# A change to a kernel

A Trainium2 kernel in Tile. Each change is traced through the code before it is run; then its result is given, and at the end why.

## The inputs

From the reference program:

~~~python
D_MODEL = 1024
BATCH = 1
SEQ = 1024
DEPTH = 2
CHUNK = 64
Q_BLOCK = 128
N_MIXERS = 4
HEAD_DIM = 64
GW = D_MODEL // N_MIXERS
HG = GW // HEAD_DIM
CG = GW // HG
DQ = HEAD_DIM // 2
RW_DECAY_RANK = 32
RW_A_RANK = 32
RW_GATE_RANK = 64
RW_GN_EPS = 64e-5
SG_CHUNK = 128
D_FF = 2816
FFN_CONV = 3
ROPE_THETA = 10000.0
EPS = 1e-6
NEG_INF = -1e30
A_SIZES = [GW, GW, GW, RW_DECAY_RANK, RW_A_RANK, RW_GATE_RANK]
B_SIZES = [GW, GW, GW]
C_SIZES = [GW, GW]
D_SIZES = [GW, GW, GW, HG]
GROUP_COLS = [sum(A_SIZES), sum(B_SIZES), sum(C_SIZES), sum(D_SIZES)]
N_IN = sum(GROUP_COLS)
kernel_name = 'hybrid_parallel_heads_streaming_encoder'
~~~

The reference program's inputs, by name, type and shape:

~~~text
x: float32 [1, 1024, 1024]
c: float32 [1, 1024]
ada_w: float32 [2, 1024, 6144]
ada_b: float32 [2, 6144]
norm1_g: float32 [2, 1024]
norm2_g: float32 [2, 1024]
w_in: float32 [2, 1024, 2948]
w_out: float32 [2, 1024, 1024]
rw_mu: float32 [2, 896]
rw_w0: float32 [2, 256]
rw_w_up: float32 [2, 32, 256]
rw_a0: float32 [2, 256]
rw_a_up: float32 [2, 32, 256]
rw_g_up: float32 [2, 64, 256]
rw_k_k: float32 [2, 256]
rw_k_a: float32 [2, 256]
rw_r_k: float32 [2, 4, 64]
rw_ln_g: float32 [2, 256]
rw_ln_b: float32 [2, 256]
df_lam_q1: float32 [2, 32]
df_lam_k1: float32 [2, 32]
df_lam_q2: float32 [2, 32]
df_lam_k2: float32 [2, 32]
df_q_g: float32 [2, 32]
df_k_g: float32 [2, 32]
df_sub_g: float32 [2, 64]
sg_w: float32 [2, 4, 128, 128]
sg_b: float32 [2, 4, 128]
sg_ln_g: float32 [2, 256]
sg_ln_b: float32 [2, 256]
fx_q_g: float32 [2, 64]
fx_k_g: float32 [2, 64]
fx_f_b: float32 [2, 4]
ffn_up: float32 [2, 1024, 5632]
ffn_conv: float32 [2, 3, 5632]
ffn_conv_b: float32 [2, 5632]
ffn_down: float32 [2, 2816, 1024]
~~~

## The kernel

This version passes the check below. Parts that the changes do not touch are left out, as marked.

~~~python
import math
from contextlib import ExitStack
import numpy as np
import concourse.bass as bass
import concourse.tile as tile
from concourse import mybir
F32 = mybir.dt.float32
F32R = mybir.dt.float32r
BF16 = mybir.dt.bfloat16
I32 = mybir.dt.int32
AF = mybir.ActivationFunctionType
ALU = mybir.AluOpType
AX = mybir.AxisListType
D = 1024
S = 1024
L = 2
FF = 2816
NFF = FF // 128
H = 512
GROUP = 4
CDEC = math.exp(-0.5)
RS_MAGIC = 0x5F3759DF + round(-13 / 27 * (1 << 23)) - (1 << 31)
_PC = {}
# ... lines 24 to 28 left out
NPC = _n
_BC = {}
# ... lines 31 to 35 left out
NBC = _n
_CS = {}
# ... lines 38 to 42 left out
NCS = _n
UA, UB, UD, UC = 7, 6, 6, 4
NU = UA + UB + UD + UC
# ... lines 46 to 48 left out
    def put(name, a):
        cs[:, _CS[name][0]:_CS[name][1]] = a
# ... lines 51 to 70 left out
class Kern:
    def __init__(self, tc, es, a):
        self.tc, self.nc, self.a = tc, tc.nc, a
        nc = tc.nc
        def pool(n, b, **k):
            return es.enter_context(tc.tile_pool(name=n, bufs=b, **k))
        PS = bass.MemoryType.PSUM
# ... lines 78 to 85 left out
        self.arena, self.cols, self.ncol = self.cst.tile([128, NCOL], F32, name="cst", tag="cst"), {}, 0
# ... lines 87 to 91 left out
    def page(self, pool, tag, shape, dt, name):
        n = math.prod(shape[1:])
        t = pool.tile([128, 512], dt, name=name, tag=tag)[0:shape[0], 0:n]
        ax = [f"a{j}" for j in range(len(shape) - 1)]
        return t if len(ax) == 1 else t.rearrange(f"p ({' '.join(ax)}) -> p {' '.join(ax)}", **dict(zip(ax, shape[1:])))
    def s2(self, shape, dt=F32, name="s2"):
        return self.page(self.p2, "s2", shape, dt, name)
    def sq(self, shape, dt=F32, name="sq"):
        return self.page(self.q2, "q2", shape, dt, name)
    def sa(self, shape, dt=F32, name="sa"):
        if self.second:
            return self.page(self.xp, "x", shape, dt, name)
        if A1P:
            return self.page(self.a1, "a1", shape, dt, name)
        return self.a1.tile(shape, dt, name=name, tag="a1")
    def sb(self, shape, dt=F32, name="sb"):
        if self.second:
            return self.page(self.mp, "m", shape, dt, name)
        return self.page(self.a2, "a2", shape, dt, name)
    def ssm(self, shape, name):
        return self.small(shape, name + ("2" if self.second else ""))
    def misca(self):
        return self.pa.tile([128, 512], F32, name="pa", tag="pa")
    def nnt(self, shape, dt=F32, name="nn"):
        return self.page(self.nn, "nn", shape, dt, name)
    def ntile(self, shape, dt=F32, name="nt"):
        return self.page(self.nt, "nt", shape, dt, name)
    def small(self, shape, name, dt=F32):
        if not SS:
            return self.sm.tile(shape, dt, name=name, tag=name)
        n = self.nsm[name] = self.nsm.get(name, -1) + 1
        return self.const(shape, f"{name} {n % NS}", dt)
    def normps(self):
        if NORMPS == "px":
            return self.misc()
        if NORMPS == "pa":
            return self.misca()
        if NORMPS == "pn":
            return self.pn.tile([128, H], F32, name="pn", tag="pn")
        return self.pm.tile([128, H], F32, name="pm", tag="pm")
    def misc(self):
        return self.px.tile([128, 512], F32, name="px", tag="px")
    def const(self, shape, name, dt=F32):
        if dt == F32R:
            return self.cst.tile(shape, dt, name=name, tag=name)
# ... lines 137 to 149 left out
    def mm(self, out, lhsT, rhs, start, stop, pos=None):
        kw = {} if pos is None else {"tile_position": pos}
        return self.nc.tensor.matmul(out, lhsT, rhs, start=start, stop=stop, **kw)
    def tt(self, out, a, b, op):
        self.nc.vector.tensor_tensor(out=out, in0=a, in1=b, op=op)
    def ts(self, out, a, s1, s2, op0, op1):
        self.nc.vector.tensor_scalar(out=out, in0=a, scalar1=s1, scalar2=s2, op0=op0, op1=op1)
    def stt(self, out, a, s, b, op0, op1):
        self.nc.vector.scalar_tensor_tensor(out=out, in0=a, scalar=s, in1=b, op0=op0, op1=op1)
    def act(self, out, in_, func, **k):
        self.nc.scalar.activation(out=out, in_=in_, func=func, **k)
# ... lines 161 to 176 left out
    def consts(self):
# ... lines 178 to 195 left out
        hr = self.cst.tile([128, 3 * 128 + 2 * NW * 1024], F32R, name="hr", tag="hr")
# ... lines 197 to 223 left out
    def load_x(self, hf, first=False):
        xs = []
        for k in range(8):
            t = self.xp.tile([128, H], F32, name="x", tag="x")
            self.nc.sync.dma_start(out=t, in_=self.x_src(hf, k, first))
            xs.append(t)
        return xs
    def x_src(self, hf, k, first):
        if first or hf not in self.xd:
            return self.a["xT"][k, :, hf * H:hf * H + H]
        return self.xd[hf][k]
    def store_x(self, hf, xs):
        if hf not in self.xd:
            self.xd[hf] = self.dr.tile([8, 128, H], F32, name=f"xd{hf}")
        for k in range(8):
            self.nc.sync.dma_start(out=self.xd[hf][k], in_=xs[k])
    def out_x(self, hf, xs):
        for k in range(8):
            self.nc.sync.dma_start(out=self.a["out"][k, :, hf * H:hf * H + H], in_=xs[k])
# ... lines 243 to 294 left out
    def ada(self, l, groups, pool, tag, apn=False):
        nc = self.nc
        for g in groups:
# ... lines 298 to 301 left out
            for kp in range(4):
                rs = []
                for kk in range(2):
                    r = pool.tile([128, 512], F32, name="ar", tag=tag)
                    nc.sync.dma_start(out=r, in_=self.a["ada"][l, g, kp][:, kk * 512:kk * 512 + 512])
                    rs.append(r)
                ps = (self.normps() if apn else self.pm.tile([128, H], F32, name="pm", tag="pm"))
# ... lines 309 to 317 left out
            ps = (self.normps() if apn else self.pm.tile([128, H], F32, name="pm", tag="pm"))
            self.mm(ps[:, 0:4], acc, self.ident[:, 0:128:32], True, True)
            self.adaout(l, g, ps)
    def adav(self, l, g, pool, tag, apn):
# ... lines 322 to 324 left out
        for kp in range(4):
            for kk in range(2):
                k = kp * 2 + kk
                r = pool.tile([128, 512], F32, name="ar", tag=tag)
# ... lines 329 to 341 left out
        ps = (self.normps() if apn else self.pm.tile([128, H], F32, name="pm", tag="pm"))
# ... lines 343 to 346 left out
    def adaout(self, l, g, ps):
        o = self.mod[l][:, g * 4:g * 4 + 4]
        self.tt(o, ps[:, 0:4], self.pc[l]["adab"][:, g * 4:g * 4 + 4], ALU.add)
        if g in (2, 3, 8, 9):
            i, j = g // 6, g % 2
            self.stt(self.sc[l][:, i * 8 + j * 4:i * 8 + j * 4 + 4], o, 1.0,
                     self.pc[l]["n1g" if i == 0 else "n2g"][:, j * 4:j * 4 + 4], ALU.add, ALU.mult)
    def norm(self, l, which, xs):
# ... lines 355 to 381 left out
        R = self.normps() if RPM else self.misc()
# ... lines 383 to 387 left out
        if RCP:
            r = self.nnt([128, H], name="R")
            self.nc.scalar.copy(out=r, in_=R)
            R = r
        hs = []
        for k in range(8):
            t = self.nnt([128, H], name="ht")
            self.stt(t, xs[k], scol[:, k:k + 1], R, ALU.mult, ALU.mult)
            h = self.hp.tile([128, H], F32R, name="hh", tag="h")
            lo = self.hp.tile([128, H], F32R, name="hl", tag="h")
# ... lines 398 to 401 left out
    def acc3(self, ps, wh, wl, a, first, last):
        ah, al = a
        i = self.mm(ps, wh, ah, first, False).ins
        if self.pacing:
            self.paced(i)
        self.mm(ps, wh, al, False, False)
        self.mm(ps, wl, ah, False, last)
    def paced(self, i):
        def dep(a, b, cls):
            self.tc.add_manual_dep(a, b.name, mybir.DependencyInfo(cls, mybir.DependencyReason.DATA), reason="pace of the main products")
        n = self.pace_n = self.pace_n + 1
        if len(self.pace) >= PACE:
            dep(i, self.pace[-PACE], mybir.DependencyClass.NoSync)
        if n % PSTEP == 0:
            m = self.nc.gpsimd.memset(self.pd[0:1, 0:1], 0.0).ins
            dep(m, i, mybir.DependencyClass.Sync)
            self.pace.append(m)
    def wload(self, src, nk, c=128):
        n = nk * c
        i = self.nw = (self.nw + 1) % NW
        h, lo = self.wh[i][:, 0:n], self.wl[i][:, 0:n]
        r = self.wr.tile([128, 1024], F32, name="wr", tag="wr")[:, 0:n]
        self.nc.sync.dma_start(out=r, in_=src)
        self.nc.scalar.copy(out=h, in_=r)
        self.tt(lo, r, h.bitcast(F32), ALU.subtract)
        return h.rearrange("p (k c) -> p k c", k=nk), lo.rearrange("p (k c) -> p k c", k=nk)
    def product(self, w, acts, m=128):
        wh, wl = w
        ps = self.pm.tile([128, H], F32, name="pm", tag="pm")
        n = len(acts)
        for k in range(n):
            self.acc3(ps[0:m, :], wh[:, k, :], wl[:, k, :], acts[k], k == 0, k == n - 1)
        return ps
    def product2(self, ws, acts):
        pss = [self.pm.tile([128, H], F32, name="pm", tag="pm") for _ in ws]
        n = len(acts)
        for k in range(n):
            for ps, (wh, wl) in zip(pss, ws):
                self.acc3(ps, wh[:, k, :], wl[:, k, :], acts[k], k == 0, k == n - 1)
        return pss
    def win(self, l, hf, hs, defer=False):
        nc = self.nc
        for g, n in (("A", UA), ("B", UB), ("D", UD), ("C", UC)):
            self.pT[l, hf, g] = self.dr.tile([n, 128, H], F32, name=f"p{g}_{l}_{hf}")
        def put(ps, g, u):
            t = self.ntile([128, H], name="pt")
            nc.scalar.copy(out=t, in_=ps)
            if g == "A" and hf == 0:
                nc.vector.tensor_copy(self.plast[:, l, u:u + 1], ps[:, H - 1:H])
            nc.sync.dma_start(out=self.pT[l, hf, g][u], in_=t)
# ... lines 452 to 458 left out
        for i, (g, u) in enumerate(units[:-2]):
            if P2 and i < 2:
                continue
            w = self.wload(self.a["win"][l, i], 8)
            put(self.product(w, hs), g, u)
            if g == "D" and u == 0:
                w = self.wload(self.a["wfl"][l], 8, 4)
                ps = self.product(w, hs, 4)
                self.forget(l, hf, ps)
            yield
        def last():
            ws = [self.wload(self.a["win"][l, i], 8) for i in (NU - 2, NU - 1)]
            for ps, (g, u) in zip(self.product2(ws, hs), units[-2:]):
                put(ps, g, u)
            yield
# ... lines 474 to 477 left out
    def forget(self, l, hf, ps):
# ... lines 479 to 488 left out
        F = self.ntile([4, H], name="fF")
# ... lines 490 to 492 left out
        fr = self.dr.tile([4, 9, H], F32, name=f"fr_{l}_{hf}")
# ... lines 494 to 508 left out
    def wout(self, l, hf, xs):
        nc = self.nc
        ys = []
        for k in range(8):
            r = self.ntile([128, H], name="yr")
            with self.tc.high_priority(offset=PO):
                nc.sync.dma_start(out=r, in_=self.yT[l, hf][k])
                h = self.hp.tile([128, H], F32R, name="yh", tag="h")
                lo = self.hp.tile([128, H], F32R, name="yl", tag="h")
# ... lines 518 to 521 left out
        def put(ps, d):
            self.stt(xs[d], ps, g1[:, d:d + 1], xs[d], ALU.mult, ALU.add)
# ... lines 524 to 530 left out
    def ffn(self, l, hf, hs, xs):
# ... lines 532 to 540 left out
        def conv(ps, i, s):
            y = self.ntile([128, H], name=f"y{s}")
            self.act(y, ps, AF.Identity, scale=cw[:, i, 2:3], bias=cb[:, i:i + 1])
            self.stt(y[:, 1:], ps[:, 0:H - 1], cw[:, i, 1:2], y[:, 1:], ALU.mult, ALU.add)
            self.stt(y[:, 2:], ps[:, 0:H - 2], cw[:, i, 0:1], y[:, 2:], ALU.mult, ALU.add)
            if hf:
                self.tt(y[:, 0:2], y[:, 0:2], self.hb[:, i, :], ALU.add)
            else:
                nc.vector.tensor_copy(self.uh[:, i, :], ps[:, H - 2:H])
            return y
        def gate(ya, yg):
            th = self.ntile([128, H], name="th")
            self.act(th, yg, AF.Tanh, scale=0.5)
            nc.gpsimd.tensor_tensor(out=ya, in0=ya, in1=yg, op=ALU.mult)
            self.stt(th, th, 1.0, ya, ALU.add, ALU.mult)
            mh = self.mp.tile([128, H], F32R, name="mh", tag="m")
            ml = self.mp.tile([128, H], F32R, name="ml", tag="m")
            nc.scalar.copy(out=mh, in_=th)
            (nc.gpsimd if MLP else nc.vector).tensor_tensor(out=ml, in0=th, in1=mh.bitcast(F32), op=ALU.subtract)
            return mh, ml
        def up(j):
            ws = [self.wload(self.a["up"][l, s * NFF + j], 8) for s in range(2)]
            if j == NFF - 1 or (P2 and j == 0):
                pa, pg = self.product2(ws, hs)
                ya, yg = conv(pa, j, 0), conv(pg, j + NFF, 1)
            else:
                ya = conv(self.product(ws[0], hs), j, 0)
                yg = conv(self.product(ws[1], hs), j + NFF, 1)
            ms[j] = gate(ya, yg)
            yield
            yield
        def down(js):
            n = len(js)
            for d in range(8):
                w = self.wload(self.a["down"][l, d, :, js[0] * 128:(js[0] + n) * 128], n)
                ps = self.product(w, [ms[j] for j in js])
                self.stt(xs[d], ps, g2[:, d:d + 1], xs[d], ALU.mult, ALU.add)
                yield
# ... lines 579 to 588 left out
    def store_y(self, l, hf, k, ps, pool=None):
        t = (pool or self.s2)([128, H], name="yst")
        self.nc.scalar.copy(out=t, in_=ps)
        self.nc.sync.dma_start(out=self.yT[l, hf][k], in_=t)
    def mixA(self, l, hf, b):
        nc = self.nc
        if hf == 0 and b == 0:
            for M in self.M:
                nc.gpsimd.memset(M, 0.0)
        lo = self.shifted(l, hf, b, 6, 1, "lora")[:, 0, :]
        self.act(lo[0:32, :], lo[0:32, :], AF.Tanh)
        self.act(lo[64:128, :], lo[64:128, :], AF.Tanh, scale=0.5)
        self.ts(lo[64:128, :], lo[64:128, :], 0.5, 0.5, ALU.mult, ALU.add)
        yield
        yield from self.piece(l, hf, b, lo)
# ... lines 604 to 621 left out
    def piece(self, l, hf, b, lo):
# ... lines 623 to 625 left out
        def four(t):
            return t.rearrange("p r (c t) -> p r c t", c=2)
        def flat(t):
            return t.rearrange("p a b -> p (a b)")
# ... lines 630 to 647 left out
        WC = self.ssm([128, 4], "WC")
# ... lines 649 to 655 left out
        RA = self.sb([128, 2, 4, 64], name="RA")
        KB = self.sb([128, 2, 4, 64], name="KB")
# ... lines 658 to 681 left out
        G = [self.sb([128, 4, 128], name=f"G{par}") for par in range(2)]
# ... lines 683 to 697 left out
        N, X, XB = self.inverse_load(G)
# ... lines 699 to 708 left out
        VS = self.sb([128, 2, 2, 128], name="VS")
# ... lines 710 to 723 left out
        Y = self.sa([128, 2, 128], name="Y")
# ... lines 725 to 730 left out
            def part(rows, r0, j):
                for hp, cc, ch in hps:
                    self.mm(ps[rows, ch], RA[:, hp, 2 * par + j, :], self.M[hp], True, False, (0, r0))
                    for p, h, hs, o in heads:
                        if p == hp:
                            self.mm(ps[rows, o], G[par][:, hp * 2 + h, rows], VS[:, hp, par, hs], False, h == 1, (0, r0))
# ... lines 737 to 775 left out
    def inverse_load(self, G):
        nc = self.nc
        NB = self.dr.tile([32, 16, 16], F32, name=f"NB{self.uid()}")
        XB = self.dr.tile([32, 16, 16], F32, name=f"XB{self.uid()}")
# ... lines 780 to 784 left out
        N = self.sa([128, 4 * 68], name="N")
        nc.sync.dma_start(out=N[:, 0:256], in_=NB.rearrange("b j t -> b (j t)").unsqueeze(1).to_broadcast([32, 4, 256]))
        X = self.ssm([128, 4, 16], "X")
        nc.vector.tensor_copy(X.rearrange("p i t -> p (i t)"), self.xinit)
        return N, X, XB
    def solve(self, N, X, XB):
        nc = self.nc
        T = self.sa([128, 256], name="T")
# ... lines 793 to 810 left out
    def inverse(self, G, XB):
        nc = self.nc
        D = self.sa([128, 4, 32], name="D")
# ... lines 814 to 822 left out
        DT = self.sa([128, 128], name="DT")
        nc.vector.transpose(out=DT, in_=D.rearrange("p i t -> p (i t)"))
        yield
        V = self.sa([128, 4, 32], name="V1")
# ... lines 827 to 838 left out
        XT = self.sa([128, 128], name="XT")
# ... lines 840 to 843 left out
        VT = self.sa([128, 4, 32], name="VT")
# ... lines 845 to 856 left out
    def uid(self):
        self._u = getattr(self, "_u", 0) + 1
        return self._u
    def prepare(self, l, hf, g, hd, finish):
# ... lines 861 to 863 left out
        self.qk[l, hf, g] = self.dr.tile([2, 512, H], F32, name=f"qk{g}_{l}_{hf}")
        self.vv[l, hf, g] = vd = self.dr.tile([128, 4, 2, 256], F32, name=f"v{g}_{l}_{hf}")
# ... lines 866 to 915 left out
    def values(self, l, hf, g, h):
        nc = self.nc
        if PVR:
            V = []
# ... lines 920 to 924 left out
        V = self.s2([128, 8, 64], name="V")
# ... lines 926 to 928 left out
    def scores(self, nk, pairs, maskR):
        out = []
        for n0 in range(0, nk, 512):
            n = min(512, nk - n0)
            S_ = self.pS.tile([128, 512], F32, name="S", tag="S")
            last = n0 + n == nk
            for i, (q, k) in enumerate(pairs):
                self.mm(S_[:, 0:n], q, k[n0 // 512][:, 0:n], i == 0, i == len(pairs) - 1 and not last)
            if last:
                self.mm(S_[:, n - 128:n], self.identR, maskR, False, True)
            out.append((S_, n))
        return out
# ... lines 941 to 987 left out
    def out_y(self, l, hf, k, y):
        ps = self.misc()
        for t in range(4):
            self.nc.tensor.transpose(ps[:, t * 128:t * 128 + 128], y[:, t, :], self.ident)
        self.store_y(l, hf, k, ps)
# ... lines 993 to 995 left out
        def rope(t, x):
            x4 = x.rearrange("p (a g d) -> p a g d", a=2, d=32)
            ra = self.sq([128, 2, 8, 32], name="ra")
            rb = self.sq([128, 2, 8, 32], name="rb")
            sb = self.rs_[:, t].unsqueeze(2).to_broadcast([128, 2, 8, 32])
            nc.gpsimd.tensor_tensor(out=rb[:, :, :, 0:16], in0=x4[:, :, :, 16:32], in1=sb[:, :, :, 0:16], op=ALU.mult)
            nc.gpsimd.tensor_tensor(out=rb[:, :, :, 16:32], in0=x4[:, :, :, 0:16], in1=sb[:, :, :, 16:32], op=ALU.mult)
            self.tt(ra, x4, self.rc_[:, t].unsqueeze(2).to_broadcast([128, 2, 8, 32]), ALU.mult)
            self.tt(ra, ra, rb, ALU.add)
            return ra.rearrange("p a g d -> p (a g d)")
        yield from self.prepare(l, hf, "B", 32, rope)
    def mixB(self, l, hf):
        nc = self.nc
        for h in range(4):
# ... lines 1010 to 1014 left out
                q = self.s2([128, H], F32R, name="qs")
                for j in range(4):
                    nc.sync.dma_start(out=q.bitcast(F32)[32 * j:32 * j + 32, :], in_=self.qk[l, hf, "B"][j % 2, r0:r0 + 32, :])
                ks = []
                for f in range(hf + 1):
                    k = self.s2([128, H], F32R, name="ks")
                    for j in range(4):
                        nc.sync.dma_start(out=k.bitcast(F32)[32 * j:32 * j + 32, :],
                                          in_=self.qk[l, f, "B"][j // 2, 256 + r0:288 + r0, :])
                    ks.append(k)
                st.append((q, ks))
            V = self.values(l, hf, "B", h)
            for t in range(4):
                nk = (hf * 4 + t + 1) * 128
                sm = self.small([128, 2], "smB")
                pp = []
                for i in range(2):
                    q, ks = st[i]
                    Ss = self.scores(nk, [(q[:, t * 128:t * 128 + 128], ks)], self.mBR)
                    pp.append(self.softmax(Ss, sm[:, i:i + 1]))
                rho = self.small([128, 1], "rho")
                nc.vector.reciprocal(out=rho, in_=sm[:, 1:2])
                self.stt(rho, rho, self.nlam, sm[:, 0:1], ALU.mult, ALU.mult)
                for (p, n), (p_, _) in zip(*pp):
                    self.stt(p[:, 0:n], p_[:, 0:n], rho, p[:, 0:n], ALU.mult, ALU.add)
                r1 = self.small([128, 1], "r1")
                nc.vector.reciprocal(out=r1, in_=sm[:, 0:1])
                yield
                self.weighted(pp[0], V, r1, y[:, t, h % 2, :])
                yield
            if h % 2:
                y8 = y.rearrange("p t h d -> p (t h) d")
                sq = self.s2([128, 8, 64], name="sqB")
                self.act(sq, y8, AF.Square)
                ss = self.small([128, 8], "ssB")
                nc.vector.tensor_reduce(out=ss, in_=sq, axis=AX.X, op=ALU.add)
                r = self.rsqrt(ss, 8, 1.0 / 64, 1e-6, "s")
                self.tt(y8, y8, r.unsqueeze(2).to_broadcast([128, 8, 64]), ALU.mult)
                self.tt(y8, y8, self.bc["dsg"].unsqueeze(1).to_broadcast([128, 8, 64]), ALU.mult)
                self.out_y(l, hf, 2 + h // 2, y.rearrange("p t h d -> p t (h d)"))
                yield
    def prepD(self, l, hf):
        def gains(t, x):
            x8 = x.rearrange("p (g d) -> p g d", d=64)
            for i, n in enumerate(("fqg", "fkg")):
                xv = x8[:, 4 * i:4 * i + 4, :]
                self.tt(xv, xv, self.bc[n].unsqueeze(1).to_broadcast([128, 4, 64]), ALU.mult)
            return x
        yield from self.prepare(l, hf, "D", 64, gains)
    def mixD(self, l, hf):
        nc = self.nc
        for h in range(4):
            if h % 2 == 0:
                y = self.s2([128, 4, 128], name="yD")
            r0 = h * 64
            q1 = self.s2([128, H], F32R, name="q1")
            q2 = self.s2([70, H], F32R, name="q2")
            qk = self.qk[l, hf, "D"]
            for j in range(2):
                nc.sync.dma_start(out=q1.bitcast(F32)[64 * j:64 * j + 64, :], in_=qk[j, r0:r0 + 64, :])
            nc.sync.dma_start(out=q2.bitcast(F32)[0:64, :], in_=qk[0, r0:r0 + 64, :])
            nc.sync.dma_start(out=q2.bitcast(F32)[64:70, :], in_=self.fr[l, hf][h, 0:6, :])
            k1s, k2s = [], []
            for f in range(hf + 1):
                qf = self.qk[l, f, "D"]
                k1 = self.s2([128, H], F32R, name="k1")
                k2 = self.s2([70, H], F32R, name="k2")
                for j in range(2):
                    nc.sync.dma_start(out=k1.bitcast(F32)[64 * j:64 * j + 64, :], in_=qf[0, 256 + r0:320 + r0, :])
                nc.sync.dma_start(out=k2.bitcast(F32)[0:64, :], in_=qf[1, 256 + r0:320 + r0, :])
                nc.sync.dma_start(out=k2.bitcast(F32)[64:70, :], in_=self.fr[l, f][h, 3:9, :])
                k1s.append(k1)
                k2s.append(k2)
            V = self.values(l, hf, "D", h)
            for t in range(4):
                nk = (hf * 4 + t + 1) * 128
                ts = slice(t * 128, t * 128 + 128)
                Ss = self.scores(nk, [(q1[:, ts], k1s), (q2[:, ts], k2s)], self.mDR)
                sm = self.small([128, 1], "smD")
                p = self.softmax(Ss, sm)
                nc.vector.reciprocal(out=sm, in_=sm)
                yield
                self.weighted(p, V, sm, y[:, t, (h % 2) * 64:(h % 2) * 64 + 64])
                yield
            if h % 2:
                self.out_y(l, hf, 6 + h // 2, y)
                yield
    def mixC(self, l, hf):
        nc = self.nc
        src = self.pT[l, hf, "C"]
        Us = [self.sq([128, 2, 256], name="U") for _ in range(2)]
        Vs = [self.sq([128, 2, 256], name="Vn") for _ in range(2)]
        for t in range(4):
            pt = self.sq([128, 4, 128], name="pc")
            nc.sync.dma_start(out=pt, in_=src[:, :, t * 128:t * 128 + 128].rearrange("u p t -> p u t"))
            ps = self.misc()
            for u in range(4):
                nc.tensor.transpose(ps[:, u * 128:u * 128 + 128], pt[:, u, :], self.ident)
            self.act(Us[t // 2][:, t % 2, :], ps[:, 0:256], AF.Gelu)
            self.act(Vs[t // 2][:, t % 2, :], ps[:, 256:512], AF.Gelu)
            yield
        mv = self.small([128, 4, 2], "cmv")
        for t in range(4):
            st = self.small([128, 6], "cst")
            nc.vector.bn_stats(out=st, in_=Vs[t // 2][:, t % 2, :])
            nc.vector.bn_aggr(out=mv[:, t, :], in_=st)
        var = self.small([128, 4], "cvar")
        nc.vector.tensor_copy(var, mv[:, :, 1])
        rs = self.rsqrt(var, 4, 1.0, 1e-6, "c")
        for t in range(4):
            v = Vs[t // 2][:, t % 2, :]
            self.ts(v, v, mv[:, t, 0:1], rs[:, t:t + 1], ALU.subtract, ALU.mult)
        for v in Vs:
            self.tt(v, v, self.bc["slng"].unsqueeze(1).to_broadcast([128, 2, 256]), ALU.mult)
            self.tt(v, v, self.bc["slnb"].unsqueeze(1).to_broadcast([128, 2, 256]), ALU.add)
        yield
        for i in range(2):
            ps = self.misc()
            o = ps.rearrange("p (g t d) -> p g t d", g=4, t=2)
            for g in range(4):
                self.mm(o[:, g], self.sgw[:, g, :], Vs[i][:, :, g * 64:g * 64 + 64], True, True)
            for g in range(4):
                u = Us[i][:, :, g * 64:g * 64 + 64]
                self.stt(u, o[:, g], self.pc[l]["sgb"][:, g:g + 1], u, ALU.add, ALU.mult)
            yield
        for k in range(2):
            ps = self.misc()
            for t in range(4):
                nc.tensor.transpose(ps[:, t * 128:t * 128 + 128], Us[t // 2][:, t % 2, k * 128:k * 128 + 128], self.ident)
            self.store_y(l, hf, 4 + k, ps, self.sq)
            yield
    def others(self, l, hf):
        pri = PRI[l * 2 + hf]
        if (l, hf) not in self.yT:
            self.yT[l, hf] = self.dr.tile([8, 128, H], F32, name=f"yT_{l}_{hf}")
        yield from self.ahead(self.prepB(l, hf), pri[1])
        if DEFER and l * 2 + hf:
            yield from weave(self.ahead(self.mixB(l, hf), pri[1]), self.ahead(self.prepD(l, hf), pri[2]), 34, WD)
            yield from weave(self.ahead(self.mixD(l, hf), pri[1]), self.ahead(self.mixC(l, hf), pri[2]), 34, WC)
            return
        yield from weave(self.ahead(self.mixB(l, hf), pri[1]), self.ahead(chain(self.prepD(l, hf), self.mixC(l, hf)), pri[2]), 34, WC)
        yield from self.ahead(self.mixD(l, hf), pri[1])
    def mixers(self, l, hf, others=None):
        others = others or self.others(l, hf)
        if (l, hf) not in self.yT:
            self.yT[l, hf] = self.dr.tile([8, 128, H], F32, name=f"yT_{l}_{hf}")
        def streams():
            if l == 0 and hf == 0:
                left = [self.mixA(l, hf, b) for b in range(4)]
                live = [left.pop(0), None]
                n = 0
                while left or any(live):
                    for i in range(2):
                        if live[i] is None and left and n >= OFF:
                            live[i] = left.pop(0)
                        if live[i] is None:
                            continue
                        self.second = i == 1
                        ok = next(live[i], 0) is None
                        self.second = False
                        if not ok:
                            live[i] = None
                    n += 1
                    yield
            else:
                for b in range(4):
                    yield from self.mixA(l, hf, b)
        return weave(self.ahead(streams(), PRI[l * 2 + hf][0]), others, STEPS_A if l or hf else STEPS_A // 2, STEPS_B)
    def ahead(self, g, n):
        while True:
            if n:
                with self.tc.high_priority(offset=n):
                    ok = next(g, 0) is None
            else:
                ok = next(g, 0) is None
            if not ok:
                return
            yield
STEPS_A, STEPS_B = 80, 90
OFF = 6
AHEAD = 3
NADA = 12
MLP = True
YLP = False
PVR = False
PACE, PSTEP = 2, 2
PACING = (1, 0, 0, 0)
PA = 5000
PM = False
PN, PO = 6000, 1
NCOL = 6728
PX = 5500
NPE = 2
DEFER, WD = True, 10
NODG = False
AP0 = False
R00, R0, R1 = 0, 0, 1
AP = "h"
AV = [[], []]
KD, KDS = 8, {5: (0, 2, 3, 5, 6), 6: (0, 1, 3, 4, 6, 7), 8: range(8), 4: (0, 2, 4, 6)}
EARLY, U0, M1, NX = 0, 24, 1, 0
NW = 3
SS, NS, A1P = True, 2, True
APN, AEV, AST = True, 2, 8
PW, PD = 12, 0
NORMPS, RCP, RPM = "pn", False, True
P2 = True
PRI = [(6000, 4000, 4000), (2000, 4000, 2000), (2000, 6000, 4000), (2000, 4000, 2500)]
WC = 16
POOLS = dict(cst=1, xp=8, wr=2, wp=3, hp=32, ar=4, mp=14, nt=8, nn=3, an=2, a1=9, a2=6, sm=2, p2=14, q2=6)
BANKS = dict(pm=2, pS=2, px=2, pa=1, pn=1)
def weave(a, b, na, nb):
    ia = ib = 0
    while a is not None or b is not None:
        if b is None or (a is not None and ia * nb <= ib * na):
            ia += 1
            if next(a, 0) == 0:
                a = None
        else:
            ib += 1
            if next(b, 0) == 0:
                b = None
        yield
def drain(g):
    for _ in g:
        pass
def side(g, n):
    for _ in range(n):
        if next(g, 0) == 0:
            return True
    return False
def beside(main, mix, units):
    total, done, i = STEPS_A + STEPS_B, 0, 0
    for _ in main:
        i += 1
        while done < total * i / units:
            done += 1
            if next(mix, 0) == 0:
                done = 1 << 30
    drain(mix)
def body(tc, a):
    with ExitStack() as es:
        K = Kern(tc, es, a)
        xs = [None, None]
        hs = [None, None]
        def norm(l, which, x):
            with tc.high_priority(offset=PN):
                return K.norm(l, which, x)
        def win(l, hf):
            hs[hf] = norm(l, 0, xs[hf])
            K.store_x(hf, xs[hf])
            xs[1 - hf] = K.load_x(1 - hf)
            yield from K.win(l, hf, hs[hf], DEFER)
        def rest(l, hf):
            yield from K.wout(l, hf, xs[hf])
            h = norm(l, 1, xs[hf])
            if K.late:
                yield from K.late
                K.late = None
            yield from K.ffn(l, hf, h, xs[hf])
        with tc.high_priority(offset=PX):
            xa = K.load_x(0, True)
        with tc.high_priority(offset=PA):
            drain(K.ada(0, [2, 0, 3, 1], *((K.mp, "m") if PM else (K.hp, "h"))))
        K.layer_params(0)
        hA = norm(0, 0, xa)
        main = K.win(0, 0, hA)
        ap = (K.hp, "h") if AP == "h" else (K.ar, "ar")
        ad = chain(K.ada(0, range(4, 12), *ap, AP0), K.ada(1, range(NADA), *ap, AP0))
        side(main, 12)
        side(ad, R00)
        xb = K.load_x(1, True)
        K.aside = True
        hB = norm(0, 0, xb)
        K.aside = False
        K.pacing = PD
        for _ in main:
            side(ad, R0)
        mix = K.mixers(0, 0)
        side(mix, 20)
        K.pacing = PACING[0]
        for _ in K.win(0, 1, hB, DEFER):
            side(mix, MIX0)
            side(ad, R1)
        K.pacing = PACING[1]
        oth = K.others(0, 1) if EARLY else None
        n = 0
        for _ in chain(ad, (None for _ in range(NX))):
            side(mix, M1)
            n += 1
            if EARLY and n > U0:
                side(oth, EARLY)
        drain(mix)
        xs[0] = K.load_x(0, True)
        later = K.ada(1, range(NADA, 12), K.ar, "ar", APN)
        def first():
            for i, _ in enumerate(rest(0, 0)):
                if i >= AST and (i - AST) % AEV == 0:
                    side(later, 1)
                yield
            drain(later)
            yield from win(1, 0)
        beside(first(), K.mixers(0, 1, oth), U1)
        K.layer_params(1)
        beside(chain(rest(0, 1), win(1, 1)), K.mixers(1, 0), U2)
        beside(rest(1, 0), K.mixers(1, 1), U3)
        K.out_x(0, xs[0])
        xs[1] = K.load_x(1)
        drain(rest(1, 1))
        K.out_x(1, xs[1])
U1, U2, U3 = 90, 60, 80
MIX0 = 7
def chain(*gs):
    for g in gs:
        yield from g
def layouts(i):
    f = {n: np.asarray(v) for n, v in i.items()}
    def cols(v):
        return v.reshape(L, -1, 128).transpose(2, 0, 1)
    def wcols(w, n):
        l, k, c = w.shape
        return w.reshape(l, k // 128, 128, n, c // n).transpose(0, 3, 2, 1, 4).reshape(l, n, 128, -1)
    fb = np.zeros((128, L, 1), np.float32)
    fb[0:4] = f["fx_f_b"].T[:, :, None]
    conv = f["ffn_conv"].reshape(L, 3, 44, 128).transpose(3, 0, 2, 1).reshape(128, L, 132)
    pc = np.concatenate([
        cols(f["norm1_g"]), cols(f["norm2_g"]), cols(f["ada_b"]), cols(f["rw_mu"]), cols(f["rw_w0"]), cols(f["rw_a0"]),
        cols(f["rw_k_k"]), cols(f["rw_k_a"]), cols(f["rw_r_k"].reshape(L, 256)), f["sg_b"].transpose(2, 0, 1),
        cols(f["rw_ln_g"]), cols(f["rw_ln_b"]), fb,
        cols(f["ffn_conv_b"]), conv], axis=2)
    bc = np.concatenate([f[n] for n in ("sg_ln_g", "sg_ln_b", "df_q_g", "df_k_g", "df_sub_g",
                                        "fx_q_g", "fx_k_g", "df_lam_q1", "df_lam_k1", "df_lam_q2", "df_lam_k2")], axis=1)
    w = f["w_in"]
    cs, xi, masks = host_constants()
    o = {
        "xT": f["x"][0].T.reshape(8, 128, S),
        "cv": f["c"][0].reshape(8, 128).T,
        "pc": pc,
        "bc": bc,
        "lora": np.concatenate([f["rw_w_up"], f["rw_a_up"], f["rw_g_up"]], axis=1),
        "sgw": f["sg_w"].transpose(0, 3, 1, 2),
        "ada": f["ada_w"].reshape(L, 4, 2, 128, 12, 512).transpose(0, 4, 1, 3, 2, 5).reshape(L, 12, 4, 128, 1024),
        "win": np.concatenate([wcols(w[:, :, 0:896], 7), wcols(w[:, :, 896:1664], 6), wcols(w[:, :, 2176:2944], 6),
                               wcols(w[:, :, 1664:2176], 4)], axis=1),
        "wfl": w[:, :, 2944:2948].reshape(L, 8, 128, 4).transpose(0, 2, 1, 3).reshape(L, 128, 32),
        "wout": wcols(f["w_out"], 8),
        "up": wcols(f["ffn_up"], 44),
        "down": wcols(f["ffn_down"], 8),
        "cs": cs,
        "xinit": xi,
        "mD": masks[0],
        "mB": masks[1],
    }
    return {n: np.ascontiguousarray(v) for n, v in o.items()}
def kernel(**inputs):
    import concourse.bacc as _bacc
    from concourse.bass_utils import run_bass_kernel_spmd as _run
    nc = _bacc.Bacc("TRN2", target_bir_lowering=False, num_devices=1)
    arrays, a = {}, {}
    for n, v in layouts(inputs).items():
        arrays[f"in_{n}"] = v
        a[n] = nc.dram_tensor(f"in_{n}", v.shape, mybir.dt.from_np(v.dtype), kind="ExternalInput").ap()
    a["out"] = nc.dram_tensor("out_x", (8, 128, S), F32, kind="ExternalOutput").ap()
    with tile.TileContext(nc, schedule_with_timeline_sim=True, auto_bufs=True) as tc:
        body(tc, a)
    r = _run(nc, [arrays], core_ids=[0])
    o = np.asarray(r.results[0]["out_x"])
    return np.ascontiguousarray(o.reshape(D, S).T).reshape(1, S, D)
~~~

## The check

Each version is built for the chip and then run in the instruction-level simulator with its race detector on. The run must end, and the outputs must be finite and agree with the reference within bounds. A version can fail by a data race, a semaphore race, a deadlock, NaN or inf, wrong values, a read of memory that it has not written, or a refusal by the build. The simulator fills memory that was never written with NaN and refuses most reads of bytes that still belong to an earlier tile. Tile gives a tile its slot at its first write; tiles of one tag take their slots in the order in which the code first writes them, while other ready work may be reordered; a deadlock over slots is found when the kernel is built. The race detector takes semaphore waits and drains, with what follows from them, as order. Queue order serves between TensorE's matmuls and transposes, except in the row-tile case below; on another engine it does not order a compute instruction's write after an earlier compute instruction's read, whatever the distance. It also counts as data races, when nothing orders them, two engines on one PSUM bank and 32-partition quadrant, reads included; two matmuls from different row tiles of one tiling mode into one bank and quadrant; and two Pool instructions in which different Q7 cores both read or both write the same 16 partitions, the cores being counted from each operand's start partition. A wait on an engine's compute instruction covers its earlier compute instructions. Most reads of SBUF or PSUM bytes last written under another tensor's name are refused, padding included.

## Change 1, to the kernel above

~~~diff
--- before.py
+++ after.py
@@ -1212,7 +1212,7 @@
 AP = "h"
 AV = [[], []]
 KD, KDS = 8, {5: (0, 2, 3, 5, 6), 6: (0, 1, 3, 4, 6, 7), 8: range(8), 4: (0, 2, 4, 6)}
-EARLY, U0, M1, NX = 0, 24, 1, 0
+EARLY, U0, M1, NX = 1, 0, 1, 0
 NW = 3
 SS, NS, A1P = True, 2, True
 APN, AEV, AST = True, 2, 8
@@ -1302,7 +1302,7 @@
         for _ in chain(ad, (None for _ in range(NX))):
             side(mix, M1)
             n += 1
-            if EARLY and n > U0:
+            if EARLY and U0 < n <= U0 + 40:
                 side(oth, EARLY)
         drain(mix)
         xs[0] = K.load_x(0, True)
~~~

### Trace

1. Hunk 1 sets `EARLY, U0, M1, NX = 1, 0, 1, 0`. `oth` becomes `K.others(0, 1)` instead of None, and goes into `K.mixers(0, 1, oth)`. Hunk 2 makes the test `EARLY and U0 < n <= U0 + 40`, so `oth` moves one step in each of loop trips 1 to 40. No shape, tag or bank count changes. The code order changes for tags s2, q2, S and px, the rotating `small` buffers, and the DRAM tiles `qk`, `vv` and `yT`.

2. Creation. `others(0,1)` is a generator and creates `yT[0,1]` at its first step. `mixers` tests `if (l, hf) not in self.yT`, so the tile is not made twice. If the ad loop had no trips, `mixers` would make it first, before the weave. The name stays single.

3. Producers of the inputs. `prepB(0,1)` and `prepD(0,1)` need the B and D units, and mixD needs `fr[0,1]`. `for _ in K.win(0, 1, hB, DEFER)` has run out before the ad loop. It emits units[:-2], so A, B, D and C0, C1 are written, with `self.forget` after D0. `qk[0,0,"B"]`, read by mixB(0,1) for f=0, comes from the first generator in `others(0,0)`, which is far past by then.

4. The last two units, C2 and C3, sit in `last()`. With `defer` true the branch is left out, but `if K.late: yield from K.late` in `rest` shows where they appear to go: inside `rest(0,0)`, after wout and the norm. mixC(0,1) reads `src[:, :, ...]`, all four u. Does the early start bring mixC ahead of that write?

5. Step count of `oth`. mixB has 4*8+2 = 34 yields and mixD 34. mixC has 4+1+2+2 = 9. `prepare` is partly left out; it has 8 yields. prepB is then steps 1-8. `weave` also yields once for each exhaustion, so mixB with prepD takes 34+8+2 = 44, steps 9-52. mixD starts at 53. In that weave, 1*16 <= 0 is false, so mixC's first step is number 54.

6. Trips: n=1 is prepB's first step, n=20 is inside mixB/prepD, and n=40 is still in that weave. At n=41 the test fails. mixC is not reached in the loop, even with prep at 3 or 4 steps (1+4+34+4+2 is above 40).

7. Then `beside(first(), ..., 90)` has total 170. After main step i, done reaches ceil(170*i/90). wout's yields are left out; it has 8 output blocks, the last two as a pair, and 7 yields. At i=7 done is 14, of which the 80/90 weave gives `oth` 7, total 47. The late products are emitted in main step 8, before step 54. The margin is about seven steps: narrow, but on the right side by these counts. The paired product makes wout shorter and the margin wider. After the write, Tile's access tracking orders mixC's DMA behind it.

8. Does `oth` run while `mix` is live? That would put mixB(0,1), with y, two q, four ks and V (8 pages), beside mixD(0,0) with 6 pages in the 14 s2 slots. It would also share the two-deep `small` names. `mix` takes 20 steps, then 7 per yield of win(0,1). win has 19 units plus the first pair, so about 20 yields: 20+140 = 160. mixers(0,0) has others at 8 + (34+17+2) + 34 = 95, and streams at about 20 per block in two lanes with OFF=6, near 48. With the exhaustion yields the sum is about 145. `mix` is exhausted before trip 1, so no doubled use arises. mixA's exact yields are left out.

9. Partners of `oth` in the loop: ada uses `self.pm` and tag "h" from hp, while mixB uses s2, pS and px. No slot is shared. Pausing at step 40 keeps about 8 s2 pages open across `drain(mix)` (empty) and `K.load_x(0, True)`, which uses tag x. mixA(0,1) then uses a1, a2 and at most a short `yst` page in s2. mixB was already woven with mixA(0,1) before. `self.second` is False after the drain.

10. Layer data: `bc`, `nlam` and `pc[0]` stay layer 0 until `K.layer_params(1)`, which follows the `beside` call. Once `oth` ends early, `weave` feeds only mixA, which needs only A units written earlier. `wout(0,1)` follows in the next `beside`.

11. Weighing: the riskiest access is mixC(0,1)'s read of C2 and C3, an unwritten DRAM read if met too early. `n <= U0 + 40` closes it by counts that rest partly on left-out yields. Second is s2 pressure, closed by `side(mix, MIX0)` having run `mix` out. The forecast is a pass.

Verdict before the run: it passes the check (chance of passing: 72 in 100).

### Result

The version passed the check.

## Why change 1 passed

A near version produced NaN or inf:

~~~text
NonfiniteError: pC_0_1_1840 has 32768 nan elements, 50%
~~~

From that version to this one:

~~~diff
--- before.py
+++ after.py
@@ -1303,5 +1303,5 @@
             side(mix, M1)
             n += 1
-            if EARLY and U0 < n <= U0 + 48:
+            if EARLY and U0 < n <= U0 + 40:
                 side(oth, EARLY)
         drain(mix)
~~~

The weakest place is mixC(0,1), which loads all four units with `src[:, :, t * 128:t * 128 + 128]`. Units C2 and C3 are the last two, and under DEFER their products are emitted from `K.late` in `rest(0,0)`, after wout and norm. Tile can order a read only after writes that come earlier in the code, so mixC must be traced after that point.

The bound `n <= U0 + 40` keeps it there. With p yields in each `prepare`, mixC starts at step 2p + 38 of `oth`. The late pair comes in step 8 of `first()`; `beside` has by then given `oth` 7 more steps: 47 in all here, and 55 in the near version if its loop has at least 48 trips. With p = 8, mixC starts at step 54: after the late writes here, before them there.

The near version's message fits. One load covers 128 × 4 × 128 = 65536 elements of `pC_0_1`, and 32768 NaN, 50%, are units 2 and 3. Only the bound differs, and the message names the tile. The rule that unwritten memory holds NaN is the check's. That the read precedes the late writes follows from the code, with the yields of wout and `prepare` not printed.

On a chip. No chip run of this version is shown, and a pass in the simulator leaves that open.

The trace in hindsight. The forecast was right. Steps 4 to 7 decided it: the late C2 and C3, mixC's first step at 54, and 47 steps reached before main step 8. The counts rest on left-out lines: p of 8 in `prepare`, wout's yields, the deferred branch of win, and in step 8 mixA's yields. Step 6 also takes for granted that the ad loop has more than 40 trips; ada's yields are not printed. The differing outcomes of bounds 40 and 48 show that it has. They also fit the placement of the late writes, and for late writes in main step 8 they put p between 5 and 8. The pass settles the s2 pressure doubt of steps 8 and 9 for this build.

To carry over. When a generator is started early by a step count, find its first read of data whose writer is deferred, and count both sides' yields, including the one `weave` gives for each exhaustion, up to that writer.
